# A change to a kernel

A Trainium2 kernel in raw Bass. Each change is traced through the code before it is run; then its result is given, and at the end why.

## The inputs

From the reference program:

~~~python
D_MODEL = 1024
BATCH = 1
SEQ = 256
DEPTH = 1
GRID_W = 64
CTX_LEN = 256
N_Q_HEADS = 8
N_KV_HEADS = 2
HEAD_DIM = 64
GROUP = N_Q_HEADS // N_KV_HEADS
ATTN_DIM = N_Q_HEADS * HEAD_DIM
KV_DIM = N_KV_HEADS * HEAD_DIM
CONV_DIM = D_MODEL - ATTN_DIM
MIX_DIM = ATTN_DIM + CONV_DIM
CONV_K = 3
OFF_K = ATTN_DIM
OFF_V = OFF_K + KV_DIM
OFF_B = OFF_V + KV_DIM
OFF_C = OFF_B + CONV_DIM
OFF_U = OFF_C + CONV_DIM
MIX_IN_DIM = OFF_U + CONV_DIM
D_FF = 2816
N_MOD = 9
ROPE_THETA = 10000.0
Q_BLOCK = 128
ATTN_SCALE = HEAD_DIM ** -0.5
EPS = 1e-6
A_GROUPS = 4
A_GROUP_DIM = 128
A_WIDTH = A_GROUPS * A_GROUP_DIM
CHUNK = 128
N_HEADS = 4
HEAD_DIM_2 = 128
B_WIDTH = N_HEADS * HEAD_DIM_2
KV_LATENT = 256
ROT_DIM = HEAD_DIM_2 // 4
IDX_HEADS = 4
IDX_DIM = 64
IDX_ROT = IDX_DIM // 4
TOPK_MAX = 256
ROPE_THETA_2 = 500000.0
N_BRANCHES = 2
PEER_HEADS = 8
PEER_KEY_DIM = 256
PEER_HALF = PEER_KEY_DIM // 2
N_KEYS = 128
N_EXPERTS = N_KEYS * N_KEYS
PEER_TOPK = 16
PEER_BLOCK = 128
def setup_inputs(seed=0):
    out = dict(first_inputs(seed))
    for name, value in second_inputs(seed + 1).items():
        if name != "x":
            out[name + "_2"] = value
    return out
def setup_inputs(seed=0):
    import zlib
    import numpy as np
    out = dict(_drawn_inputs(seed))
    spreads = {}
    factors = {'norm_ffn1': 3.909,
     'q_norm': 5.591,
     'k_norm': 5.942,
     'attn_out_norm': 3.184,
     'conv_out_norm': 3.26,
     'norm_ffn2': 3.898,
     'norm1_g_2': 2.845,
     'v_norm_g_2': 26.821,
     'v_norm_b_2': 25.757,
     'kv_norm_g_2': 8.0,
     'q_norm_g_2': 8.0,
     'k_norm_g_2': 8.0,
     'norm2_g_2': 37.784,
     'spatial_b_2': 3.754}
    for name, (base, spread) in spreads.items():
        noise = np.random.default_rng([zlib.crc32(name.encode()), seed]).standard_normal(out[name].shape)
        drawn = base * np.exp(spread * noise) if base else spread * noise
        out[name] = __import__('jax').numpy.asarray(drawn.astype(out[name].dtype))
    for name, factor in factors.items():
        out[name] = (out[name] * factor).astype(out[name].dtype)
    return out
~~~

## The kernel

This version passes the check below. Parts that the changes do not touch are left out, as marked.

~~~python
from contextlib import ExitStack
import numpy as np
import concourse.bass as bass
from concourse import mybir
F32 = mybir.dt.float32
U32 = mybir.dt.uint32
I32 = mybir.dt.int32
FR = mybir.dt.float32r
ALU = mybir.AluOpType
ACT = mybir.ActivationFunctionType
AX = mybir.AxisListType.X
EPS = 1e-6
# ... lines 13 to 24 left out
KCN = 0
# ... lines 26 to 35 left out
class Tally:
    def __init__(self, sem, step=1):
        self.sem, self.step, self.n, self.value, self.counted = sem, step, 0, {}, False
    def to(self, *name):
        self.n += 1
        self.value[name] = self.n * self.step
        return self.sem, self.step
    def also(self, *name):
        self.value[name] = self.n * self.step
    def at(self, *name):
        return self.sem, self.value[name] if self.counted else self.value.get(name, self.step)
    def now(self):
        return self.sem, self.n * self.step
class Once:
    def __init__(self, e):
        self.e, self.met = e, {}
    def wait_ge(self, sem, value):
        if self.met.get(sem.name, 0) < value:
            self.met[sem.name] = value
            self.e.wait_ge(sem, value)
# ... lines 56 to 60 left out
class Banks:
    def __init__(self):
        self.of = {}
        self.restart()
    def restart(self):
        self.turn, self.held, self.use, self.i = list(range(6)), set(), {}, 0
    def order(self, turn):
        self.turn, self.i = list(turn), 0
    def take(self, key):
        while True:
            b = self.turn[self.i % len(self.turn)]
            self.i += 1
            if b not in self.held:
# ... lines 74 to 97 stand in the diff
GROUPS = (range(0, 3), range(3, 6), range(6, 8))
def outs(st_, rn):
    if (st_, rn) == ("f1", 1):
        return ([(d, 0, 512) for d in range(JOINT)] + [(d, 0, 256) for d in range(JOINT, 8)]
                + [(d, 256, 512) for d in range(JOINT, 8)])
    return [(d, 0, 512 if st_ == "f1" else 256) for d in range(8)]
# ... lines 104 to 179 left out
    at = {1: [("query", 4, 0, 128)], 2: [("query", 5, 0, 128)], 11: [("query", 6, 0, 128)], 12: [("query", 7, 0, 128)],
          13: [("norm", 1)], 14: [("turn_h", 1, 0), ("turn_h", 1, 1)]}
# ... lines 182 to 187 left out
    at = {}
# ... lines 189 to 233 left out
        at, n = min(free)
# ... lines 235 to 237 left out
        times, before = use.get(n, (0, None))
# ... lines 239 to 241 left out
def program(nc, T, out, dbg=None):
    ctx = ExitStack()
    with ctx:
        def sb(name, shape, dt=F32):
            return ctx.enter_context(nc.sbuf_tensor(name, shape, dt))
        def sem(name):
            return ctx.enter_context(nc.semaphore(name))
        mm, ac, dv, po = (Tally(sem(n)) for n in ("pe_group", "act_result", "dve_result", "pool_result"))
        s_hi, s_lo = sem("high_part"), sem("low_part")
# ... lines 251 to 257 stand in the diff
        banks = Banks()
        psum = [ctx.enter_context(nc.psum_tensor(f"ps{i}", [128, 512], F32)) for i in range(8)]
        ring = sb("ring", [128, NS, 1024])
        with ExitStack() as once:
            WR, HR, AR = (once.enter_context(nc.sbuf_tensor(n, [128, w], FR))
                          for n, w in (("WR", 8192), ("HR", 8192), ("AR", 11264)))
# ... lines 264 to 266 left out
        XT = sb("XT", [128, 8, 512])
        AB = sb("AB", [128, 6144])
# ... lines 269 to 274 left out
        kc = sb("kc", [128, KCN])
# ... lines 276 to 279 left out
        small = sb("small", [128, 64])
# ... lines 281 to 283 left out
        def K(n):
            return kc[:, KC[n][0]:KC[n][1]]
        def Hp(k, a, b_):
            return Hs[:, 0, k, a:b_], Hs[:, 1, k, a:b_]
        def sq(a, b_):
            return sqf[:, 256 * a:256 * b_]
        def R(a, b_):
            return Rf[:, 256 * a:256 * b_]
# ... lines 292 to 317 left out
        MXR = AR[:, 0:4096].rearrange("p (h k t) -> p h k t", h=2, k=8)
# ... lines 319 to 387 left out
        W, TILES = [], {}
# ... lines 389 to 453 left out
        s_g = [sem(f"row_in{i}") for i in range(NB)]
        PEER, GB = peer_order(NE, [x[0] for x in later])
# ... lines 456 to 458 left out
        def halves(m):
            _, nk, cols = W[m]
# ... lines 461 to 466 left out
        def bank_of(*key):
            return psum[banks.of.get(key, 0)]
# ... lines 469 to 476 left out
        def S(k):
            return work[:, 512 * k:512 * k + 512]
# ... lines 479 to 484 left out
        def tensor_program(e):
            q = Once(e)
            banks.restart()
            def bank(*key):
                b, before = banks.take(key)
                if before:
                    q.wait_ge(*emptied(before))
                return psum[b]
            def bank_index(*key):
                bank(*key)
                return banks.of[key]
# ... lines 496 to 499 left out
            def project(key, rhs, N, ready):
# ... lines 501 to 510 left out
                mm.also(*key)
            def total(key, N, lhs, part, summed, rest=None, rest_in=None):
                o = bank(*key)[:, 0:N]
                q.wait_ge(*summed)
                x = e.matmul(o, K(lhs), part, start=True, stop=rest is None)
                if rest is not None:
                    q.wait_ge(*rest_in)
                    x = e.matmul(o, K(lhs), rest, start=False, stop=True)
                x.then_inc(*mm.to(*key))
            q.wait_ge(s_c, 32)
            banks.order(range(8))
            for s in OPEN:
                if s[0] == "ada":
                    j = s[1]
                    o = bank("ada", j)
                    q.wait_ge(*ac.at("silu c"))
                    for which in range(2):
                        r = LOADS.index(("ada", j, which))
                        q.wait_ge(*landed(r))
                        w = ring[:, r % NS, :].rearrange("p (k c) -> p k c", k=8)
                        for k in range(8):
# ... lines 532 to 534 left out
                            if k >= 4:
                                x.then_inc(*mm.to("ada", j, which))
                elif s[0] == "column":
                    o = bank("column", s[1])
                    q.wait_ge(*ac.at("ps", "ada", s[1]))
                    for which in range(2):
# ... lines 541 to 553 stand in the diff
                    q.wait_ge(*ac.at("diag x", 1))
                    q.wait_ge(*dv.at("diag x", 3))
                    for t_ in range(4):
                        x = e.matmul(o[:, 128 * t_:128 * t_ + 128], K("ones"), S(8)[:, 128 * t_:128 * t_ + 128],
                                     start=True, stop=True)
                    x.then_inc(*mm.to("spread"))
                else:
                    _, k, ms = s
                    for m in ms:
                        w_ = ("gate", "up")[m % 2]
                        if k == 0:
                            banks.held.add(bank_index("f1", w_, m // 2))
                        q.wait_ge(s_lo, m + 1)
                        wh, wl = halves(m)
                        q.wait_ge(*dv.at("f1", "h", k))
                        x = three(bank_of("f1", w_, m // 2)[:, :], (wh[:, k, :], wl[:, k, :]), Hp(k, 0, 512), k == 0, k == 7)
                        if k == 7:
                            x.then_inc(*mm.to("w", m))
                            mm.also("f1", w_, m // 2)
            banks.held.clear()
            def ffn(st_, N, rounds):
                for rn, js in enumerate(rounds):
                    Ar = AR[:, :].rearrange("p (h k t) -> p h k t", h=2, k=len(js))
                    if st_ == "f2":
                        for ks in (range(0, 6), range(6, 8)):
                            for w in ("gate", "up"):
                                m = last_tile(st_, w, 0)
                                o = (bank(st_, w, 0) if ks[0] == 0 else bank_of(st_, w, 0))[:, 0:258]
# ... lines 582 to 586 left out
                                if ks[0]:
                                    x.then_inc(*mm.to("w", m))
                                    mm.also(st_, w, 0)
                        total(("rms", "mo"), 256, "ones", sq(0, 1), po.at("sq", "mo", 6), sq(1, 2), dv.at("sqlast", "mo"))
# ... lines 591 to 607 left out
            for s in MIX:
                if s[0] == "proj" and s[1] in ("q", "kv"):
                    _, w, c = s
# ... lines 611 to 682 left out
                elif s[0] == "out":
                    _, w, c = s
# ... lines 685 to 717 left out
            for s in SEC:
# ... lines 719 to 748 left out
                elif s[0] == "rope2":
                    _, w, j = s
# ... lines 751 to 763 left out
                elif s[0] == "ix":
                    _, i, p = s
# ... lines 766 to 847 left out
            for s in PEER:
                if s[0] == "gather" and s[1:] == (0, 0):
                    banks.order(range(4))
                if s[0] == "wb":
                    _, t_, c = s
# ... lines 853 to 879 left out
                elif s[0] == "norm":
# ... lines 881 to 884 left out
                    x.then_inc(*mm.to("rms", "wo", s[1]))
                elif s[0] == "route" and s[3] == 0:
                    _, t_, hd, _ = s
# ... lines 888 to 895 left out
                elif s[0] == "turn_h":
                    _, t_, h = s
# ... lines 898 to 902 left out
                elif s[0] == "turn_y":
                    _, t_, h = s
# ... lines 905 to 908 left out
                elif s[0] == "second":
                    _, t_, k0 = s
                    ab = 6 - 2 * t_
                    for k in (k0, k0 + 1):
                        n, times, _ = GB[t_, k]
                        if k == 0:
                            for b in (ab, ab + 1):
                                q.wait_ge(*emptied(banks.use[b]))
                        q.wait_ge(*ac.at("diag", t_, k))
# ... lines 918 to 925 left out
        def scalar_program(e):
            q = Once(e)
            done = [0]
            def hi(upto):
                while done[0] < min(upto + 1, NW):
                    m = done[0]
                    done[0] += 1
                    _, nk, cols = W[m]
                    q.wait_ge(*landed(ring_of(m)))
                    if m >= NSP:
                        q.wait_ge(*mm.at("w", m - NSP))
                    e.copy(WS[:, m % NSP, 0, 0:nk * cols], ring[:, ring_of(m) % NS, 0:nk * cols]).then_inc(s_hi, 1)
            def hi_for(*key):
                hi(last_tile(*key) + AHEAD)
            def evac(dst, key, src):
                q.wait_ge(*mm.at(*key))
                e.copy(dst, src).then_inc(*ac.to("ps", *key))
                ac.also(*key)
            def root(key, r):
                q.wait_ge(*dv.at("recip", *key))
                e.activation(r, r, ACT.Sqrt).then_inc(*ac.to("root", *key))
            def shifted(key, k, f, ns, sh):
                for s in range(ns):
                    a = slice(256 * s, 256 * s + 256)
                    q.wait_ge(*dv.at(key, "f", k, s))
                    e.activation(Hp(k, a.start, a.stop)[0], F[:, f, a], ACT.Identity, bias=sh[:, s:s + 1]).then_inc(
                        *ac.to(key, "hi", k, s))
            q.wait_ge(s_c, 32)
            q.wait_ge(*po.at("c rows"))
# ... lines 955 to 961 stand in the diff
                e.copy(arow[:, j, :], bank_of("ada", j)[:, 0:256]).then_inc(*ac.to("ps", "ada", j))
            def column(k):
# ... lines 964 to 994 stand in the diff
                for rn, js in enumerate(rounds):
                    for j in js:
                        hi_for(st_, "up", j)
                        if st_ == "f2":
                            q.wait_ge(*dv.at("shift", "gate", j))
                            e.activation(raw_gate(j), raw_gate(j), ACT.Silu, bias=raw_shift(j, 0)).then_inc(*ac.to("silu", j))
                            continue
                        q.wait_ge(*mm.at(st_, "gate", j))
                        if j >= 2:
                            q.wait_ge(*dv.at(st_, "act", j - 2))
                        e.activation(sg[:, j % 2, 0:N], bank_of(st_, "gate", j)[:, 0:N], ACT.Silu).then_inc(
                            *ac.to("ps", st_, "gate", j))
                    for d, a, _ in outs(st_, rn):
                        hi_for(st_, "out", rn, d, a)
                        if rn == len(rounds) - 1:
                            squares(d, a)
            def squares(key, k, src, ready, first, via):
                if k == 7:
                    return
                q.wait_ge(*ready)
                if k > via[1]:
                    q.wait_ge(*po.at("sq", via[2], k - via[1]))
                e.activation(first if k == 0 else via[0](k), src, ACT.Square).then_inc(*ac.to("sq", key, k))
            def mix_high(t_, k):
                a = slice(256 * t_, 256 * t_ + 256)
                q.wait_ge(*dv.at("mix", "f", k, t_))
                e.activation(Hp(k, a.start, a.stop)[0], F[:, k % 3, a], ACT.Identity,
                             bias=M[:, 24 + k, t_:t_ + 1]).then_inc(*ac.to("mix", "hi", k, t_))
            def squares_f1(d, a):
                if d < JOINT:
                    squares("f1", d, XT[:, d, :], dv.at("f1", "x", d, 256), sq(0, 2), (lambda k: sq(2, 4), 1, "f1"))
# ... lines 1026 to 1031 left out
                if d < 7:
                    q.wait_ge(*dv.at("f1", "x", d, a))
                    q.wait_ge(*(po.at("sq", "f1", JOINT - 1) if d == JOINT else po.at("sq", key, d - 1)))
                    e.activation(sq(2 + t_, 3 + t_), XT[:, d, a:a + 256], ACT.Square).then_inc(*ac.to("sq", key, d))
                if t_ == 1 and d == JOINT:
                    root(("f1", 0), R(2, 3))
# ... lines 1038 to 1045 left out
            for s in MIX:
                if s[0] == "proj":
                    _, w, j = s
# ... lines 1049 to 1068 left out
                elif s[0] == "front":
# ... lines 1070 to 1073 left out
                    e.activation(Pb[:, n % 4, :], bank_of("s", n)[:, :], ACT.Exp, bias=hs[:, 72 + n:73 + n],
                                 scale=hs[:, 24 + n:25 + n], accum_out=hs[:, 88 + n:89 + n]).then_inc(*ac.to("ps", "s", n))
# ... lines 1076 to 1087 left out
                elif s[0] == "cn" and s[1] == 2 and s[2] < 4:
                    k = s[2]
                    q.wait_ge(*dv.at("mixf", k))
                    e.copy(MX[k][0], F[:, k % 3, 0:256]).then_inc(*ac.to("mx hi", k))
                elif s[0] == "an" and s[2] == 0:
                    i = s[1]
                    q.wait_ge(*dv.at("ps", "o", i))
                    e.activation(R(2, 4), aN[:, i, :], ACT.Square, accum_out=hs[:, 120 + i:121 + i]).then_inc(
# ... lines 1096 to 1098 left out
                elif s[0] == "an" and s[2] == 3:
                    i = s[1]
                    q.wait_ge(*mm.at("turn", "a", i))
                    e.copy(MXR[:, 0, 4:8, 128 * i:128 * i + 128],
                           bank_of("turn", "a", i)[:, :].rearrange("p (j q) -> p j q", j=4)).then_inc(*ac.to("mxa hi", i))
# ... lines 1104 to 1118 left out
            def squares_f2(d, a):
# ... lines 1120 to 1125 left out
                for key, first, scale, o in (("f2", 0, 1.0, 0), ("f2g", 1, C("g_fin")[:, d:d + 1], 1)):
# ... lines 1127 to 1131 left out
                    e.activation(sq(first, first + 1) if d == 0 else sq(2 + o, 3 + o), XT[:, d, 0:256], ACT.Square,
                                 scale=scale).then_inc(*ac.to("sq", key, d))
# ... lines 1134 to 1141 left out
            for s in SEC:
                if s[0] == "proj":
                    _, w, j = s
# ... lines 1145 to 1165 left out
                elif s[0] == "ix":
                    _, i, p = s
# ... lines 1168 to 1217 left out
            for s in PEER:
                if s[0] == "wo out":
                    _, t_, d = s
# ... lines 1221 to 1226 left out
                elif s[0] == "query out":
                    _, j, a, z = s
# ... lines 1229 to 1239 left out
                elif s[0] == "sub out":
                    _, t_, hd = s
# ... lines 1242 to 1246 left out
                    e.activation(sub[:, u, :], bank_of("sub", t_, hd)[:, 0:256], ACT.Copy,
                                 scale=rt_[:, t_:t_ + 1]).then_inc(*ac.to("ps", "sub", t_, hd))
                    ac.also("sub", t_, hd)
                elif s[0] == "exp":
                    _, t_, hd = s
# ... lines 1252 to 1256 left out
                elif s[0] == "turn_h out":
                    _, t_, h = s
                    q.wait_ge(*mm.at("turn_h", t_, h))
                    q.wait_ge(*ac.at("root", "wo", t_))
                    e.activation(hN[:, t_, 512 * h:512 * h + 512], bank_of("turn_h", t_, h)[:, :], ACT.Copy,
                                 scale=rt_[:, t_:t_ + 1]).then_inc(*ac.to("ps", "turn_h", t_, h))
                    ac.also("turn_h", t_, h)
                elif s[0] == "second":
                    _, t_, k0 = s
                    for ks in alone(t_, k0):
# ... lines 1267 to 1271 left out
                        for k in ks:
                            e.activation(av[:, t_, k:k + 1], av[:, t_, k:k + 1], ACT.Copy,
                                         scale=gate[:, t_, k:k + 1]).then_inc(*ac.to("weight", t_, k))
                        for k in ks:
# ... lines 1276 to 1278 left out
                            e.activation(D[:, nd % 8, :], K("ident"), ACT.Copy, scale=av[:, t_, k:k + 1]).then_inc(
                                *ac.to("diag", t_, k))
                            nd += 1
        def vector_program(e):
            q = Once(e)
            done, ada, junked = [0], [16], []
            def lo(upto):
                while done[0] < min(upto + 1, NW):
                    m = done[0]
                    done[0] += 1
                    _, nk, cols = W[m]
# ... lines 1290 to 1294 left out
            def ada_row(i, src, n):
                for s in range(n):
# ... lines 1297 to 1299 left out
                    e.tensor_tensor_reduce(o, src, sbc[:, s, :], 1.0, 0.0, ALU.mult, ALU.add,
                                           Mr[:, i, s:s + 1]).then_inc(*dv.to("ada row", i, s))
                    if o is junk:
                        junked[:] = [dv.now()]
            def ada_rows(n):
                for _ in range(n):
                    i = ada[0]
                    if i == 72:
                        return
                    ada[0] += 1
                    which, j = divmod(i, 8)
                    n_ = 2 if which < 5 else 1
                    s_ = (i - 16) % 3
                    q.wait_ge(*ac.at("silu rows"))
                    q.wait_ge(s_a[s_], 16 * ((i - 16) // 3 + 1))
                    ada_row(i, AB[:, 3072 + 1024 * s_:4096 + 1024 * s_], n_)
                    dv.also("ada used", i)
                    if j == 7:
                        q.wait_ge(*dv.now())
                        e.tensor_tensor(M[:, 8 * which:8 * which + 8, 0:n_], Mr[:, 8 * which:8 * which + 8, 0:n_],
                                        BA[:, 8 * which:8 * which + 8].unsqueeze(2).broadcast_to([128, 8, n_]),
                                        ALU.add).then_inc(*dv.to("M", which))
            def recip(key, r, N, inv, mul=None):
                q.wait_ge(*mm.at("rms", *key))
                src = bank_of("rms", *key)[:, 0:N]
                if mul is None:
                    e.tensor_scalar(r, src, inv, EPS, ALU.mult, ALU.add).then_inc(*dv.to("ps", "rms", *key))
                else:
                    q.wait_ge(*dv.now())
                    e.scalar_tensor_tensor(out=r, in0=src, scalar=inv, in1=mul, op0=ALU.mult, op1=ALU.mult).then_inc(
                        *dv.to("ps", "rms", *key))
                    q.wait_ge(*dv.now())
                    e.tensor_scalar(r, r, EPS, None, ALU.add).then_inc(*dv.to("eps", *key))
                q.wait_ge(*dv.now())
                e.reciprocal(r, r).then_inc(*dv.to("recip", *key))
            def last_square(key, src, dst, ready, scale=1.0):
                q.wait_ge(*ready)
                e.scalar_tensor_tensor(out=dst, in0=src, scalar=scale, in1=src, op0=ALU.mult, op1=ALU.mult).then_inc(
                    *dv.to("sqlast", key))
                if not isinstance(scale, float):
                    q.wait_ge(*dv.now())
                    e.tensor_scalar(dst, dst, scale, None, ALU.mult).then_inc(*dv.to("sqlast", key))
            def parts(dst, src, *name):
                e.tensor_copy(dst[0], src).then_inc(*dv.to(*name, "hi"))
                q.wait_ge(*dv.now())
                e.tensor_tensor(dst[1], src, dst[0].bitcast(F32), ALU.subtract).then_inc(*dv.to(*name))
            def low_shifted(key, k, f, ns, sh):
                for s in range(ns):
                    a = slice(256 * s, 256 * s + 256)
                    hi, low = Hp(k, a.start, a.stop)
                    q.wait_ge(*ac.at(key, "hi", k, s))
                    e.scalar_tensor_tensor(out=low, in0=F[:, f, a], scalar=sh[:, s:s + 1], in1=hi.bitcast(F32),
                                           op0=ALU.add, op1=ALU.subtract).then_inc(*dv.to(key, "h", k, s))
                dv.also(key, "h", k)
            def modulated(key, gain, ish, ns, r, free_f):
                while ("M", ish + 1) not in dv.value or ada[0] < 8 * ish + 16:
                    ada_rows(1)
                sh, scl = M[:, 8 * ish:8 * ish + 8, :], M[:, 8 * ish + 8:8 * ish + 16, :]
                q.wait_ge(*dv.at("M", ish + 1))
                e.scalar_tensor_tensor(out=co[:, :, 0:ns], in0=scl[:, :, 0:ns], scalar=1.0,
# ... lines 1360 to 1371 stand in the diff
                    x = e.tensor_scalar(M[:, 8 * ch + j, :], bank_of("column", j)[:, 2 * which:2 * which + 2],
                                        BA[:, 8 * ch + j:8 * ch + j + 1], None, ALU.add)
                    x.then_inc(*dv.to("M", ch, j))
                dv.also("ps", "column", j)
            def scaled(j):
                q.wait_ge(*dv.at("M", 0, j))
                e.scalar_tensor_tensor(out=co[:, j, :], in0=M[:, 8 + j, :], scalar=1.0,
                                       in1=C("g_ffn1")[:, j:j + 1].broadcast_to([128, 2]), op0=ALU.add,
                                       op1=ALU.mult).then_inc(*dv.to("f1", "co", j))
                q.wait_ge(*dv.now())
                q.wait_ge(*mm.at("spread"))
                if j >= 3:
                    q.wait_ge(*dv.at("f1", "h", j - 3))
                for s in range(2):
                    a = slice(256 * s, 256 * s + 256)
                    e.scalar_tensor_tensor(out=F[:, j % 3, a], in0=XT[:, j, a], scalar=co[:, j, s:s + 1],
                                           in1=bank_of("spread")[:, a], op0=ALU.mult, op1=ALU.mult).then_inc(
                                               *dv.to("f1", "f", j, s))
                dv.also("ps", "spread")
            for s, j in OPEN_DVE:
                if s == "lo":
                    lo(j)
                elif s == "made":
                    made(j)
                elif s == "scaled":
                    scaled(j)
                elif s == "low":
                    low_shifted("f1", j, j % 3, 2, M[:, j, :])
                else:
                    recip(("x",), small[:, 0:4], 4, 1.0 / 1024)
                    q.wait_ge(*ac.at("root", "x"))
                    for t_ in range(2, 4):
                        e.tensor_scalar(S(8)[:, 128 * t_:128 * t_ + 128], K("ident"), small[:, t_:t_ + 1], None, ALU.mult).then_inc(
                            *dv.to("diag x", t_))
            def ffn(st_, N, rounds, im, rows, after):
                ns = N // 256
                for rn, js in enumerate(rounds):
# ... lines 1409 to 1416 stand in the diff
                            g_, u_ = raw_gate(j), raw_up(j)
                            og, ou = bank_of(st_, "gate", j), bank_of(st_, "up", j)
                            q.wait_ge(*mm.at(st_, "gate", j))
                            e.tensor_tensor(g_, og[:, 0:256], R(2, 3), ALU.mult).then_inc(*dv.to("gate", j))
                            e.tensor_copy(raw_shift(j, 0), og[:, 256:257]).then_inc(*dv.to("ps", st_, "gate", j))
                            dv.also("shift", "gate", j)
                            q.wait_ge(*mm.at(st_, "up", j))
                            e.tensor_tensor(u_, ou[:, 0:256], R(2, 3), ALU.mult).then_inc(*dv.to("up", j))
                            e.tensor_copy(raw_shift(j, 1), ou[:, 256:257]).then_inc(*dv.to("ps", st_, "up", j))
                            q.wait_ge(*dv.now())
                            q.wait_ge(*ac.at("silu", j))
# ... lines 1428 to 1437 left out
                        if rn:
                            q.wait_ge(*mm.at(st_, "out", rn - 1, 7, 0))
                        parts((Ar[:, 0, i, :], Ar[:, 1, i, :]), g_, st_, "act", j)
                    if rn == 0:
                        while ("M", im + 2) not in dv.value or ada[0] < 8 * im + 24:
                            ada_rows(1)
# ... lines 1444 to 1446 left out
                    for d, a, z in outs(st_, rn):
# ... lines 1448 to 1451 left out
                        q.wait_ge(*mm.at(st_, "out", rn, d, a))
                        q.wait_ge(*dv.at(st_, "m2h"))
                        for s in range(a // 256, z // 256):
                            o = slice(256 * s, 256 * s + 256)
                            if rn:
                                q.wait_ge(*dv.at(st_, "x", d, 256 * s, rn - 1))
                            e.scalar_tensor_tensor(out=XT[:, d, o], in0=bank_of(st_, "out", rn, d, a)[:, o.start - a:o.stop - a],
                                                   scalar=m2h[:, d, s:s + 1], in1=XT[:, d, o], op0=ALU.mult,
                                                   op1=ALU.add).then_inc(*dv.to("ps", st_, "out", rn, d, a))
# ... lines 1461 to 1466 left out
            def mix_root(t_):
                r = R(2 + t_, 3 + t_)
                q.wait_ge(*mm.at("rms", "f1", t_))
                e.tensor_scalar(r, bank_of("rms", "f1", t_)[:, 0:256], 1.0 / 1024, EPS, ALU.mult, ALU.add).then_inc(
                    *dv.to("ps", "rms", "f1", t_))
                q.wait_ge(*dv.now())
                e.reciprocal(r, r).then_inc(*dv.to("recip", "f1", t_))
            def mix_scale(t_, k):
                a = slice(256 * t_, 256 * t_ + 256)
                q.wait_ge(*ac.at("root", "f1", t_))
                if k >= 3:
                    q.wait_ge(*dv.at("mix", "h", k - 3, t_))
                e.scalar_tensor_tensor(out=F[:, k % 3, a], in0=XT[:, k, a], scalar=co[:, k, t_:t_ + 1],
                                       in1=R(2 + t_, 3 + t_), op0=ALU.mult, op1=ALU.mult).then_inc(*dv.to("mix", "f", k, t_))
            def mix_low(t_, k):
                a = slice(256 * t_, 256 * t_ + 256)
                hi, low = Hp(k, a.start, a.stop)
                q.wait_ge(*ac.at("mix", "hi", k, t_))
# ... lines 1485 to 1518 left out
                e.tensor_tensor(tmp, src, sin, ALU.mult).then_inc(*dv.to("ps", "rope", *key))
# ... lines 1520 to 1522 left out
            def scaled(key, X, gain, r):
# ... lines 1524 to 1552 left out
            for s in MIX:
                if s[0] == "proj":
                    _, w, j = s
# ... lines 1556 to 1602 left out
                elif s[0] == "conv":
                    _, j, part = s
# ... lines 1605 to 1634 left out
                elif s[0] == "an":
                    _, i, p = s
# ... lines 1637 to 1656 left out
                    else:
                        hi, low = (MXR[:, n, 4:8, 128 * i:128 * i + 128] for n in range(2))
# ... lines 1659 to 1730 left out
            e.tensor_scalar(ra, bank_of("rms", "f2")[:, 0:256], 1.0 / 1024, EPS, ALU.mult, ALU.add).then_inc(
                *dv.to("ps", "rms", "f2"))
# ... lines 1733 to 1736 left out
            e.scalar_tensor_tensor(out=rc, in0=bank_of("rms", "f2g")[:, 0:256], scalar=1.0 / 1024, in1=rc, op0=ALU.mult,
                                   op1=ALU.add).then_inc(*dv.to("ps", "rms", "f2g"))
# ... lines 1739 to 1815 left out
            for s in SEC:
# ... lines 1817 to 1822 left out
                elif s[0] == "roped2":
                    _, w, j = s
# ... lines 1825 to 1831 left out
                    e.tensor_tensor(ki, o[:, 0:256], rt[:, 3, :], ALU.mult).then_inc(*dv.to("ps", "rope", w, j))
# ... lines 1833 to 1838 left out
                elif s[0] == "scr":
                    _, i, p = s
# ... lines 1841 to 1873 left out
                    e.tensor_scalar(rq, bank_of("rms", "q2")[:, 0:8], 128 * EPS, None, ALU.add).then_inc(
                        *dv.to("ps", "rms", "q2"))
# ... lines 1876 to 1923 left out
                elif s[0] == "za":
                    c = s[1]
                    hi, low = (Hs[:, n, 0:4, 256 + 128 * c:384 + 128 * c] for n in range(2))
# ... lines 1927 to 2007 left out
            for s in PEER:
                if s[0] == "wb out":
                    gate_wb(*s[1:])
                elif s[0] == "wo out":
                    _, t_, d = s
# ... lines 2013 to 2025 left out
                elif s[0] == "dot":
                    _, t_, k0 = s
                    q.wait_ge(*ac.at("turn_h", t_, 1))
                    for k in (k0, k0 + 1):
                        n, times, _ = GB[t_, k]
# ... lines 2031 to 2034 left out
                elif s[0] == "finish":
                    t_ = s[1]
                    ab = 6 - 2 * t_
                    for h in range(2):
                        a = slice(512 * h, 512 * h + 512)
                        q.wait_ge(*(mm.at("row", t_, 127) if h else mm.at("row half", t_)))
                        e.tensor_copy(hN[:, t_, a], psum[ab + h][:, :]).then_inc(*dv.to("y", t_, h))
        def pool_program(e):
# ... lines 2043 to 2047 left out
                    e.tensor_tensor(dst, dst, via(k), ALU.add).then_inc(*po.to("sq", key, k))
            e.memset(AA[:, 4096:4352], 0.0).then_inc(*po.to("c rows"))
            for i in range(16, 72):
# ... lines 2051 to 2053 left out
                else:
                    q.wait_ge(*dv.at("ada used", i - 3))
                e.dma_start(AB[:, 3072 + 1024 * s_:4096 + 1024 * s_], T["w_adaT"][i]).then_inc(s_a[s_], 16)
# ... lines 2057 to 2061 left out
                    e.tensor_tensor(sq(t_, t_ + 1), sq(t_, t_ + 1), sq(2 + t_, 3 + t_), ALU.add).then_inc(*po.to("sq", key, k))
# ... lines 2063 to 2075 left out
                    e.tensor_tensor(sq(o, o + 1), sq(o, o + 1), sq(2 + o, 3 + o), ALU.add).then_inc(*po.to("sq", key, k))
            q.wait_ge(*mm.at("f2", "out", 0, 7, 0))
            e.dma_start(wuk.rearrange("p k c -> p (k c)"), T["wuk"][0]).then_inc(s_uk, 16)
            e.dma_start(wuv.rearrange("p k c -> p (k c)"), T["wuv"][0]).then_inc(s_uk, 16)
# ... lines 2080 to 2094 left out
            for k in range(8):
                q.wait_ge(*ac.at("root", "f2"))
                e.tensor_scalar(xs[k], xs[k], C("g_fin")[:, k:k + 1], None, ALU.mult).then_inc(*po.to("x gained", k))
                q.wait_ge(*po.now())
                e.tensor_tensor(xs[k], xs[k], R(3, 4), ALU.mult).then_inc(*po.to("x1", k))
            for s in PEER:
                if s[0] != "gather":
                    continue
                _, t_, k0 = s
                q.wait_ge(*(dv.at("idx half") if (t_, k0) < (0, 8) else dv.at("idx", t_, k0 // 16)))
                for k in (k0, k0 + 1):
# ... lines 2106 to 2116 left out
                    e.indirect_dma_start(gbuf[n], None, T["puv"], bass.IndirectOffsetOnAxis(
                        ap=idx[:, t_, k:k + 1], axis=0)).then_inc(s_g[n], 16)
        def sync_program(e):
            q = Once(e)
            e.dma_start(cv[:, :], T["cvec"]).then_inc(s_c, 16)
            e.dma_start(kc[:, 0:KC["ones"][1]], T["kcst"][:, 0:KC["ones"][1]]).then_inc(s_c, 16)
# ... lines 2123 to 2130 stand in the diff
                        e.dma_start(sbc[:, i, :], T[name].partition_broadcast(128)).then_inc(s_sb, 16)
                    continue
                for which in range(1 if isinstance(n, str) else 2):
                    if r >= NS:
                        q.wait_ge(*start_used(r - NS))
                    src = W[LOADS[r][1]][0] if isinstance(n, str) else T["w_ada"][8 * (1 - which) + n]
# ... lines 2137 to 2139 left out
            for m in range(4, NW):
                src, nk, cols = W[m]
                r = NA + m
                if m == 6:
                    e.dma_start(kc[:, KC["ones"][1]:KCN], T["kcst"][:, KC["ones"][1]:KCN]).then_inc(s_c3, 16)
                if m == first_mo:
                    q.wait_ge(*dv.at("M", 8))
                    for i, n in enumerate(("vg", "vb", "bs")):
                        e.dma_start(bc[:, i, :], T[n].partition_broadcast(128)).then_inc(s_c2, 16)
                    e.dma_start(aon, T["aon"].partition_broadcast(128)).then_inc(s_aon, 16)
                    e.dma_start(wsp, T["wsp"]).then_inc(s_c2, 16)
                    e.dma_start(posi, T["pos"].partition_broadcast(128)).then_inc(s_c2, 16)
# ... lines 2152 to 2156 left out
            for i, (w, n) in enumerate(RAW):
# ... lines 2158 to 2166 left out
                e.dma_start(raw_at(i), T[w][n]).then_inc(s_raw[s_], 16)
                if i == 15:
                    q.wait_ge(*dv.at("ps", "wa", 3))
                    e.dma_start(skw, T["sk"]).then_inc(s_k, 16)
# ... lines 2171 to 2183 left out
        def _(e):
            tensor_program(e)
        @block.vector
        def _(e):
            vector_program(e)
        @block.scalar
        def _(e):
            scalar_program(e)
        @block.gpsimd
        def _(e):
            pool_program(e)
        @block.sync
        def _(e):
# ... lines 2197 to 2248 left out
def layout(i):
# ... lines 2250 to 2252 left out
    mi, w2 = i["w_mix_in"][0], i["w_in_2"][0]
# ... lines 2254 to 2283 left out
        "w2": tiles(w2r), "w2v": wide(w2[:, 512:1024], 512),
# ... lines 2285 to 2291 left out
def kernel(**inputs):
# ... lines 2293 to 2296 left out
    arrays, T = {}, {}
    for name, a in lay.items():
        a = np.ascontiguousarray(a)
        arrays[f"in_{name}"] = a
        T[name] = nc.dram_tensor(f"in_{name}", a.shape, mybir.dt.from_np(a.dtype), kind="ExternalInput").ap()
# ... lines 2302 to 2306 left out
~~~

## The check

Each version is built for the chip and then run in the instruction-level simulator with its race detector on. The run must end, and the outputs must be finite and agree with the reference within bounds. A version can fail by a data race, a semaphore race, a deadlock, NaN or inf, wrong values, a read of memory that it has not written, or a refusal by the build. The simulator fills memory that was never written with NaN and refuses most reads of bytes that still belong to an earlier tile.

## Change 1, to the kernel above

~~~diff
--- before.py
+++ after.py
@@ -74,24 +74,24 @@
                 break
         before, self.use[b], self.of[key] = self.use.get(b), key, b
         return b, before
-BEGIN = ("x", 0, 1, 2, "w0", "w1", 3, "w2", 4, "w3", 5, 6, 7, "c")
+BEGIN = ("x", 0, "w0", 1, "w1", 2, 3, "w2", 4, "w3", 5, 6, 7, "c")
+WARM = 5
 LOADS = []
 for _n in BEGIN:
     if _n not in ("x", "c"):
         LOADS += [("w", int(_n[1]))] if isinstance(_n, str) else [("ada", _n, 0), ("ada", _n, 1)]
 def steps(ks, ms):
     return [("f1", k, ms) for k in ks]
-OPEN = [("ada", 0), ("sum",), ("ada", 1), ("column", 0), ("spread",), ("ada", 2), ("column", 1)]
-OPEN += steps([0], (0,)) + [("column", 2), ("ada", 3)] + steps([0], (1,)) + steps([1], (0, 1)) + [("column", 3), ("ada", 4)]
-OPEN += steps([2], (0, 1)) + steps(range(0, 3), (2,)) + [("column", 4), ("ada", 5)] + steps([3], (0, 1, 2))
-OPEN += [("column", 5), ("ada", 6)] + steps([4], (0, 1, 2)) + [("column", 6), ("ada", 7)] + steps(range(0, 3), (3,))
-OPEN += [("column", 7)] + steps(range(3, 5), (3,)) + steps(range(5, 8), (0, 1)) + steps(range(5, 8), (2, 3))
-OPEN_DVE = [("made", 0), ("spread", 0), ("scaled", 0), ("lo", 0), ("low", 0), ("made", 1), ("scaled", 1), ("lo", 1), ("low", 1),
-            ("made", 2), ("scaled", 2), ("made", 3), ("low", 2), ("lo", 2), ("scaled", 3), ("made", 4), ("low", 3), ("lo", 3),
-            ("scaled", 4)]
-for _j in range(5, 8):
-    OPEN_DVE += [("made", _j), ("low", _j - 1), ("scaled", _j)]
-OPEN_DVE += [("low", 7)]
+OPEN = [("warm", WARM), ("sum", 0), ("warm", 1), ("sum", 1), ("warm", 1), ("sum", 2), ("sum", 3), ("ada", 0), ("column", 0),
+        ("spread",), ("ada", 1), ("column", 1)]
+OPEN += steps([0], (0,)) + [("ada", 2)] + steps([0], (1,)) + [("column", 2)] + steps([1], (0, 1)) + [("ada", 3)]
+OPEN += steps([2], (0,)) + [("column", 3)] + steps([2], (1,)) + steps([0], (2,)) + [("ada", 4)] + steps([1, 2], (2,))
+OPEN += [("column", 4)] + steps([3], (0, 1, 2)) + [("ada", 5)] + steps([0], (3,)) + [("column", 5)] + steps(range(1, 4), (3,))
+OPEN += [("ada", 6)] + steps([4], (0, 1)) + [("column", 6)] + steps([4], (2, 3)) + [("ada", 7)] + steps([5], (0, 1))
+OPEN += [("column", 7)] + steps([6, 7], (0, 1)) + steps(range(5, 8), (2, 3))
+OPEN_DVE = [("root", 0), ("lo", 0), ("made", 0), ("scaled", 0), ("low", 0), ("made", 1), ("scaled", 1), ("lo", 1), ("low", 1)]
+for _j in range(2, 8):
+    OPEN_DVE += [("made", _j), ("scaled", _j)] + [("lo", _j)] * (_j < 4) + [("low", _j)]
 JOINT = 3
 BMID = {3: ("qi", 1), 6: ("ki", 0)}
 UNSCALED = ("qi", "ki", "ck")
@@ -251,7 +251,7 @@
         s_w = [sem(f"weights_in{i}") for i in range(NS)]
         s_a = [sem(f"ada_rows_in{i}") for i in range(3)]
         s_c, s_c2, s_c3, s_sb = (sem(n) for n in ("vectors_in", "gating_consts_in", "consts_in", "c_rows_in"))
-        s_x = [sem("x_in0"), sem("x_in1")]
+        s_x = [sem(f"x_in{i}") for i in range(4)]
         s_raw = [sem(f"whole_weights_in{i}") for i in range(24)]
         s_uk, s_k, s_out, s_aon = sem("wuk_wuv_in"), sem("subkeys_in"), sem("out_stored"), sem("attn_out_gain_in")
         tallies = (mm, ac, dv, po)
@@ -541,13 +541,18 @@
                         x = e.matmul(o[:, 2 * which:2 * which + 2], arow[:, s[1], 128 * which:128 * which + 128], K("pick"),
                                      start=True, stop=True)
                     x.then_inc(*mm.to("column", s[1]))
+                elif s[0] == "warm":
+                    for _ in range(s[1]):
+                        e.matmul(psum[7][:, 0:256], K("ones"), kc[:, 0:256], start=True, stop=True)
                 elif s[0] == "sum":
-                    o = bank("rms", "x")
-                    q.wait_ge(*dv.at("sq", "x"))
+                    i = s[1]
+                    o = bank_of("rms", "x") if i else bank("rms", "x")
+                    q.wait_ge(*dv.at("sq", "x", i))
                     for t_ in range(4):
-                        x = e.matmul(o[:, t_:t_ + 1], S(0)[:, 128 * t_:128 * t_ + 128], K("ones")[:, 0:1],
-                                     start=t_ == 0, stop=t_ == 3)
-                    x.then_inc(*mm.to("rms", "x"))
+                        x = e.matmul(o[:, t_:t_ + 1], S(2 * i)[:, 128 * t_:128 * t_ + 128], K("ones")[:, 0:1],
+                                     start=i == t_ == 0, stop=i == t_ == 3)
+                    if i == 3:
+                        x.then_inc(*mm.to("rms", "x"))
                 elif s[0] == "spread":
                     o = psum[bank_index("spread")]
                     banks.held.add(banks.of["spread",])
@@ -955,7 +960,7 @@
             e.activation(scv[:, :, 0:2], C("c2").rearrange("p (k s) -> p k s", k=8), ACT.Silu).then_inc(*ac.to("silu c"))
             e.activation(small[:, 4:5], K("ones")[:, 0:1], ACT.Sqrt).then_inc(*ac.to("table"))
             def square_x(k):
-                q.wait_ge(s_x[k // 4], 16)
+                q.wait_ge(s_x[k // 2], 16)
                 e.activation(S(k), XT[:, k, :], ACT.Square).then_inc(*ac.to("sq", "x", k))
             def row_out(j):
                 q.wait_ge(*mm.at("ada", j, 1))
@@ -964,31 +969,22 @@
                 shifted("f1", k, k % 3, 2, M[:, k, :])
             for k in range(7):
                 square_x(k)
+            hi(0)
             row_out(0)
             root(("x",), small[:, 0:4])
             q.wait_ge(*ac.now())
             for t_ in range(2):
                 e.activation(S(8)[:, 128 * t_:128 * t_ + 128], K("ident"), ACT.Copy, scale=small[:, t_:t_ + 1]).then_inc(
                     *ac.to("diag x", t_))
+            column(0)
             row_out(1)
-            hi(0)
-            row_out(2)
-            column(0)
             hi(1)
             column(1)
-            row_out(3)
-            column(2)
-            hi(2)
-            row_out(4)
-            column(3)
-            hi(3)
-            row_out(5)
-            column(4)
-            row_out(6)
-            column(5)
-            row_out(7)
-            column(6)
-            column(7)
+            for k in range(2, 8):
+                row_out(k)
+                if k < 4:
+                    hi(k)
+                column(k)
             q.wait_ge(s_sb, 32)
             e.activation(AB[:, 0:2048], AB[:, 0:2048], ACT.Silu).then_inc(*ac.to("silu rows"))
             def ffn(st_, N, rounds, squares):
@@ -1360,12 +1356,12 @@
                                        in1=C(gain).unsqueeze(2).broadcast_to([128, 8, ns]), op0=ALU.add,
                                        op1=ALU.mult).then_inc(*dv.to(key, "co"))
             q.wait_ge(s_c, 32)
-            for a, b_, last in ((0, 1, 1), (2, 3, 3), (0, 2, 3), (4, 5, 5), (0, 4, 5), (6, 7, 6), (0, 6, 6)):
-                q.wait_ge(*ac.at("sq", "x", last))
-                if b_ == 5:
-                    last_square("x", XT[:, 7, :], S(7), (s_x[1], 16))
-                q.wait_ge(*dv.now())
-                e.tensor_tensor(S(a), S(a), S(b_), ALU.add).then_inc(*dv.to("sq", "x"))
+            for i in range(4):
+                q.wait_ge(*ac.at("sq", "x", min(2 * i + 1, 6)))
+                if i == 3:
+                    last_square("x", XT[:, 7, :], S(7), (s_x[3], 16))
+                    q.wait_ge(*dv.now())
+                e.tensor_tensor(S(2 * i), S(2 * i), S(2 * i + 1), ALU.add).then_inc(*dv.to("sq", "x", i))
             def made(j):
                 q.wait_ge(*mm.at("column", j))
                 for which, ch in enumerate((1, 0)):
@@ -1409,8 +1405,8 @@
                     Ar = AR[:, :].rearrange("p (h k t) -> p h k t", h=2, k=len(js))
                     for i, j in enumerate(js):
                         lo_for(st_, "gate", j)
-                        if rows:
-                            ada_rows(1 + (i % 2 == 0))
+                        if rows and (rn or i):
+                            ada_rows(1 + (i % 2 == 0 or (not rn and i < 4)))
                         lo_for(st_, "up", j)
                         g_ = sg[:, j % 2, 0:N]
                         if st_ == "f2":
@@ -2123,8 +2119,8 @@
             r = 0
             for n in BEGIN:
                 if n == "x":
-                    for k in range(0, 8, 4):
-                        e.dma_start(XT[:, k:k + 4, :], T["xT"][:, k:k + 4, :]).then_inc(s_x[k // 4], 16)
+                    for k in range(0, 8, 2):
+                        e.dma_start(XT[:, k:k + 2, :], T["xT"][:, k:k + 2, :]).then_inc(s_x[k // 2], 16)
                     continue
                 if n == "c":
                     for i, name in enumerate(("c", "cctx")):
~~~

### Trace

1. The diff, in order.
 - `BEGIN` is reordered, `WARM = 5` is added, and `OPEN` and `OPEN_DVE` are rewritten: ring load order, PE bank turns, DVE order.
 - `s_x`: two semaphores become four.
 - PE: `warm` writes `psum[7][:, 0:256]`, and `sum` becomes four steps reading S(0), S(2), S(4), S(6).
 - ACT: `s_x[k // 2]`, with `hi`, `row_out` and `column` reordered.
 - DVE: a chain of seven adds becomes four pair adds under `("sq", "x", i)`.
 - `ffn`: `ada_rows` calls are redistributed.
 - Sync: x is loaded in four pieces.

2. x loads. `range(0, 8, 2)` gives k = 0, 2, 4, 6 on s_x[0..3], +16 each, one DMA per semaphore. `square_x(k)` waits `s_x[k // 2]`: k=0 on s_x[0], k=3 on s_x[1], k=6 on s_x[3]. `last_square` reads XT[:, 7] after `(s_x[3], 16)`. The Trainium skill's DMA page says only the full 16 means all data landed; each wait asks for exactly that. `scaled` reads XT after `mm.at("spread")`, which follows rms, the adds and all squares, so all four pieces are covered.

3. Pair adds. i=0 waits sq 1 and adds S(0)+S(1); i=1 waits sq 3; i=2 waits sq 5; i=3 waits sq 6, writes S(7), waits `dv.now()`, then adds S(6)+S(7). Does the missing `dv.now()` for i<3 expose a read after write? The pairs are disjoint and their inputs come from ACT, so no DVE result is read there. Only i=3 needs the wait, and it has it. Every square is summed once: 0 to 7.

4. `sum`. `start=i == t_ == 0` is true only at i=0, t_=0; `stop=i == t_ == 3` only at the end. The PSUM page says the first start clears bits over the whole bank and quadrants, so columns 1 to 3 at i=0 overwrite. At i=1..3 all four columns have bits set and accumulate. Could the interleaved `warm` starts clear those bits? They hit bank 7; `("rms", "x")` takes bank 0 as the first take. The increment on the last matmul covers the group, since matmuls complete in order. S(2i) is read after `dv.at("sq", "x", i)`. In the printed lines no later writer of S is seen before `recip`; S(8) is separate.

5. `warm`. Operands are `K("ones")` and `kc[:, 0:256]`, fp32 from SBUF, N=256, after `q.wait_ge(s_c, 32)`. Is column 255 inside the first load, which ends at `KC["ones"][1]`? The KC lines are left out, but ACT uses `K("ident")` and DVE too after s_c alone, so ident (128 wide) and ones (128 wide, as `spread` fills 128 partitions) both lie in that load: at least 256 columns. No engine reads bank 7 until `ada 2`, whose matmuls follow warm on PE and whose reader waits `mm`. That write-after-write is closed by PE order.

6. Banks by hand, order 0..7: rms 0, ada0 1, column0 2, spread 3 (held), ada1 4, column1 5, gate0 6 (held), ada2 7, up0 0 (held, after rms), column2 1, ada3 2, column3 4, gate1 5 (held), ada4 7, column4 1, ada5 2, up1 4 (held), column5 7, ada6 1, column6 2, ada7 7, column7 1. Each retake waits on an `emptied` reader, for example up0 on recip's read, gate1 on made 1, up1 on made 3, column5 on row_out 4, ada7 on made 5, column7 on row_out 6. All these readers are issued without needing the waiting PE step. After OPEN the next turn is 2, 3, then 4 (up1), whose release needs j=1's own work and what stands before it on ACT and DVE, none of it behind that PE step. No cycle.

7. Opening dependencies. DVE `("root", 0)` falls to the `else` branch: recip x waits `mm` rms, complete after sum 3. ACT does hi(0), row_out(0), then root, then diag 0 and 1; row_out(0) needs only ada 0. PE column 0 needs row_out 0; spread needs ACT diag and DVE diag, both reachable. DVE made 0 follows column 0; scaled 0 follows spread; ACT column(0) follows scaled 0. Then ada 1 on PE, row_out(1), column 1, made 1, scaled 1. `("lo", 0)` needs hi(0), issued early.

8. Middle and last trips. ACT k=3: row_out(3), hi(3), column(3). PE ada 3 sits after column 2 and steps 1, needing row_out(2) and low 1: both earlier. ada 4 needs lo 2 and low 2, not hi(3). `steps([0], (3,))` needs lo 3, after made 3 and scaled 3, which need column 3, already issued. For k=7: row_out(7) needs ada 7 on PE, behind steps 4; low 4 is ready by ACT column(4). Column 7 then made 7. No loop closes.

9. Ring. r: ada0 0-1, w0 2, ada1 3-4, w1 5, ada2 6-7, ada3 8-9, w2 10, ada4 11-12, w3 13, the rest to 19. Does a load wait on a use that needs that load or a later one? hi(2) needs r=10, whose slot predecessor is r≤9; ada 3 is consumed without hi(2). hi(3) needs r=13; ada 4 is consumed without hi(3). So any NS is safe for these opening loads. `start_used` and `ring_of` are left out; the names suggest `LOADS` drives them.

10. Steps coverage. m=0 and 1: k 0,1,2,3,4,5,6,7. m=2: 0, 1-2, 3, 4, 5-7. m=3: 0, 1-3, 4, 5-7. Each starts at k=0 and stops at 7, in its own bank. F slot reuse: `scaled(3)` waits `f1 h 0`; that still holds.

11. `ada_rows` in round 0: old i=0..3 gave 2+1+2+1=6, new gives 0+2+2+2=6; then equal. `("M", im + 2)` is still forced by the `while`. Waits live inside `ada_rows`, so moving calls drops none.

12. hi(0) and lo(0) now write WS before spread is done. Whether WS shares bytes with work is in left-out lines; distinct names and the printed views show no overlap. Two added semaphores are small against the 256 on the core, of which some are reserved.

13. Nothing found fails on the printed lines. The riskiest new access is the four-part accumulation in bank 0 amid warm starts, closed by `i == t_ == 0` and warm's fixed `psum[7]`. The expected result is that it passes, with residual risk in left-out aliasing.

Verdict before the run: it passes the check (chance of passing: 85 in 100).

### Result

The version passed the check. It also gave the right result on a Trainium2 chip.

## Why change 1 passed

A near version deadlocked:

~~~text
DeadlockException: Deadlock detected!
simulate(): machine quiescent with 66 timeline(s) still parked — deadlock:
  core 0 I-10650: parked on SemWait { wait: SyncWait { sync_type: semaphore, id: 102, ant_name: Some("dve_result"), wait_mode: sem_ge_imm, wait_value: Some(29), wait_reg: None }, receive_overhead_ns: 8 }
  core 0 I-13253: parked on SemWait { wait: SyncWait { sync_type: semaphore, id: 102, ant_name: Some("dve_result"), wait_mode: sem_ge_imm, wait_value: Some(55), wait_reg: None }, receive_overhead_ns: 8 }
[cut]
~~~

From that version to this one (the hunks that bear on the fault; 11 others are left out):

~~~diff
--- before.py
+++ after.py
@@ -83,16 +83,14 @@
 def steps(ks, ms):
     return [("f1", k, ms) for k in ks]
-OPEN = [("warm",)] + [("sum", _k) for _k in range(8)] + [("ada", 0), ("column", 0), ("ada", 1), ("column", 1)]
-OPEN += steps([0], (0,)) + [("ada", 2)] + steps([0], (1,)) + [("column", 2)] + steps([1], (0, 1)) + [("ada", 3)] + steps([2], (0, 1))
-OPEN += [("column", 3)] + steps([0], (2,)) + [("ada", 4)] + steps([1, 2], (2,)) + [("column", 4)] + steps([3], (0, 1, 2))
-OPEN += [("ada", 5)] + steps([0], (3,)) + [("column", 5)] + steps(range(1, 4), (3,)) + [("ada", 6)] + steps([4], (0, 1))
-OPEN += [("column", 6)] + steps([4], (2, 3)) + [("ada", 7)] + steps([5], (0, 1)) + [("column", 7)] + steps([6, 7], (0, 1))
-OPEN += steps(range(5, 8), (2, 3))
-OPEN_DVE = [("root", 0), ("made", 0), ("scaled", 0), ("lo", 0), ("low", 0), ("made", 1), ("scaled", 1), ("lo", 1), ("low", 1),
-            ("made", 2), ("scaled", 2), ("made", 3), ("low", 2), ("lo", 2), ("scaled", 3), ("made", 4), ("low", 3), ("lo", 3),
-            ("scaled", 4)]
-for _j in range(5, 8):
-    OPEN_DVE += [("made", _j), ("low", _j - 1), ("scaled", _j)]
-OPEN_DVE += [("low", 7)]
+OPEN = [("warm", WARM), ("sum", 0), ("warm", 1), ("sum", 1), ("warm", 1), ("sum", 2), ("sum", 3), ("ada", 0), ("column", 0),
+        ("spread",), ("ada", 1), ("column", 1)]
+OPEN += steps([0], (0,)) + [("ada", 2)] + steps([0], (1,)) + [("column", 2)] + steps([1], (0, 1)) + [("ada", 3)]
+OPEN += steps([2], (0,)) + [("column", 3)] + steps([2], (1,)) + steps([0], (2,)) + [("ada", 4)] + steps([1, 2], (2,))
+OPEN += [("column", 4)] + steps([3], (0, 1, 2)) + [("ada", 5)] + steps([0], (3,)) + [("column", 5)] + steps(range(1, 4), (3,))
+OPEN += [("ada", 6)] + steps([4], (0, 1)) + [("column", 6)] + steps([4], (2, 3)) + [("ada", 7)] + steps([5], (0, 1))
+OPEN += [("column", 7)] + steps([6, 7], (0, 1)) + steps(range(5, 8), (2, 3))
+OPEN_DVE = [("root", 0), ("lo", 0), ("made", 0), ("scaled", 0), ("low", 0), ("made", 1), ("scaled", 1), ("lo", 1), ("low", 1)]
+for _j in range(2, 8):
+    OPEN_DVE += [("made", _j), ("scaled", _j)] + [("lo", _j)] * (_j < 4) + [("low", _j)]
 JOINT = 3
 BMID = {3: ("qi", 1), 6: ("ki", 0)}
~~~

The place that could break is PE order against DVE order in the opening. In the near version `OPEN` puts `steps([2], (0, 1))` before `("column", 3)`, while `OPEN_DVE` puts `("made", 3)` before `("low", 2)`. PE waits on `dv.at("f1", "h", k)` for k=2, which `low` 2 signals. DVE cannot reach `low` 2, because `made` 3 waits on `mm.at("column", j)`, behind that PE step. That is a cycle.

The part of the message that is shown names two waits, both on `dve_result`, for 29 and 55. The near version's lines for the squares and the root are not printed, so its `dv.to` calls cannot be counted, and neither value is pinned to a step. Engines waiting for DVE ticks that never come are what a DVE stopped at `made` 3 would leave.

This version keeps column 3 behind a step 2, but its loop emits `("made", _j), ("scaled", _j)`, the optional `lo`, then `("low", _j)`: `low` 2 comes before `made` 3. Columns 5, 6 and 7 sit behind steps no later than 3, 4 and 5, so each needed `low` is earlier.

The kernel before the change also had `("made", 3), ("low", 2)`, protected by `("column", 3)` standing before `steps([2], (0, 1))`. The rule comes from the code: in-order engine streams must not wait on each other in a ring.

The trace in hindsight. The forecast was right. Steps 6 to 8 decided it by walking the banks and the PE, ACT and DVE orders; step 8 closed the loop question. It covered `lo` 3 and column 7 explicitly, but never set `low` 2 against column 3, the pair on which the near version hung, and step 13 named the bank 0 accumulation as the riskiest place instead. Recounting the bank turns, the `LOADS` indices 0 to 19 and the `ada_rows` sum of 6 gives the same values. Steps 5, 9 and 12 rested on left-out lines: `KC`, `start_used` and `ring_of`, and the layout of `WS`. The passing run settles those doubts in the simulator, and the chip gave the right result.

To carry over. When opening steps are reordered on two in-order engines, for each `made` j list the PE steps ahead of column j, and check that every `low` those steps wait on precedes `made` j in the DVE list.
